# A change to a kernel

A Trainium2 kernel in raw Bass. Each change is traced through the code before it is run; then its result is given, and at the end why.

## The inputs

From the reference program:

~~~python
D_MODEL = 1024
BATCH = 1
SEQ = 512
DEPTH = 2
GRID_W = 64
CTX_LEN = 256
HEAD_DIM = 64
GQA_Q_HEADS = 8
GQA_KV_HEADS = 2
GQA_GROUP = GQA_Q_HEADS // GQA_KV_HEADS
DIFF_HEADS = 4
DIFF_V_DIM = 2 * HEAD_DIM
CONV_CH = 512
CONV_WIDTH = 31
D_FF = -(-8 * D_MODEL // (3 * 256)) * 256
Q_BLOCK = 128
ROPE_THETA = 10000.0
EPS = 1e-6
ATTN_SCALE = HEAD_DIM ** -0.5
GQA_Q_W = GQA_Q_HEADS * HEAD_DIM
GQA_KV_W = GQA_KV_HEADS * HEAD_DIM
DIFF_QK_W = DIFF_HEADS * 2 * HEAD_DIM
DIFF_V_W = DIFF_HEADS * DIFF_V_DIM
CONV_IN_W = 2 * CONV_CH
IN_WIDTHS = (GQA_Q_W, GQA_KV_W, GQA_KV_W, DIFF_QK_W, DIFF_QK_W, DIFF_V_W, CONV_IN_W)
D_IN = sum(IN_WIDTHS)
IN_OFFSETS = tuple(int(v) for v in np.cumsum(IN_WIDTHS)[:-1])
N_BRANCH = 3
kernel_name = "hybrid_gqa_diffattn_conformer_prefix_dit"
~~~

The reference program's inputs, by name, type and shape:

~~~text
x: float32 [1, 512, 1024]
c: float32 [1, 1024]
ctx: float32 [1, 256, 1024]
c_ctx: float32 [1024]
w_mod: float32 [2, 1024, 6144]
b_mod: float32 [2, 6144]
g_norm1: float32 [2, 1024]
w_in: float32 [2, 1024, 3328]
w_gate: float32 [2, 1024, 3072]
b_gate: float32 [2, 3072]
g_q_gqa: float32 [2, 64]
g_k_gqa: float32 [2, 64]
g_q_diff: float32 [2, 64]
g_k_diff: float32 [2, 64]
lambda_q1: float32 [2, 64]
lambda_k1: float32 [2, 64]
lambda_q2: float32 [2, 64]
lambda_k2: float32 [2, 64]
g_subln: float32 [2, 128]
w_dw: float32 [2, 31, 512]
b_dw: float32 [2, 512]
g_conv_ln: float32 [2, 512]
b_conv_ln: float32 [2, 512]
w_a: float32 [2, 512, 1024]
w_b: float32 [2, 512, 1024]
w_c: float32 [2, 512, 1024]
w_out: float32 [2, 1024, 1024]
g_norm2: float32 [2, 1024]
w_ffn_in: float32 [2, 1024, 5632]
w_ffn_out: float32 [2, 2816, 1024]
~~~

## The kernel

This version passes the check below. Parts that the changes do not touch are left out, as marked.

~~~python
from contextlib import ExitStack, contextmanager
import math
import numpy as np
import concourse.bass as bass
from concourse import mybir
F32 = mybir.dt.float32
F32R = mybir.dt.float32r
ALU = mybir.AluOpType
ACT = mybir.ActivationFunctionType
AX_X = mybir.AxisListType.X
P = 128
D = 1024
KC = D // P
DEPTH = 2
LAT, CTX = 512, 256
TOK = LAT + CTX
# ... lines 17 to 20 left out
CONV_CH, TAPS = 512, 31
CC = CONV_CH // P
# ... lines 23 to 27 left out
HEADS = 8
# ... lines 29 to 36 left out
OPENING = [6, 4]
# ... lines 38 to 40 left out
SLOTS, STAGES = 3, 2
EARLY = 4
# ... lines 43 to 47 left out
MOD_GROUP = 256
# ... lines 49 to 52 left out
STREAMS = [2, 2, 2, 1, 1, 1, 1]
# ... lines 54 to 58 left out
TURNED = [0, 1, 2, 6, 3, 4, 5]
RAW_SLOTS = 4
SOON = [SH2, SC2]
# ... lines 62 to 64 left out
V_BMOD = V_C + KC * 2
# ... lines 66 to 69 left out
V_BDW = V_GSUB + DEPTH
# ... lines 71 to 74 left out
K_COS, K_SIN, K_ONES, K_BLOCK, K_ID = 0, LAT, 2 * LAT, 2 * LAT + P, 2 * LAT + 2 * P
# ... lines 76 to 79 left out
    def at(self, name, off=0):
        v = self.n.get(name, 0) + off
        for i, per in self.loops:
            if per.get(name):
                v = i * per[name] + v
        return v
    def pair(self, name, off=0):
        return self.banks[name][self.n.get(name, 0) + off]
    def step(self, name, k=1):
        self.n[name] = self.n.get(name, 0) + k
# ... lines 90 to 97 left out
def merge_order(l):
    half = lambda q, here=True: [("mod", q, None)] if l == 0 and here else []
    order = [("gate", 0, j) for j in range(EARLY)]
    for b in range(2):
        for j in range(KC):
            here = b == 0 and j >= EARLY
            order += half(0, here) + ([("gate", b, j)] if b or j >= EARLY else [])
            order += half(1, here) + [("branch", b, j)]
    order += [("gate", 2, j) for j in AHEAD[l]] + [("gate", 2, 0)]
    for j in range(KC):
        order += ([("gate", 2, j)] if j and j not in AHEAD[l] else []) + [("branch", 2, j)]
    return order
def weight_tiles(upto=None):
    w = []
    for l in range(DEPTH):
        w += [KC * P] * 26
        if l == upto:
            return w
        w += [CC * P if kind == "branch" else KC * P for kind, _, _ in merge_order(l)]
        w += [KC * P] * KC
        for g, (_, n) in enumerate(GROUPS):
            w += [KC * P] * (2 * n) + [n * P] * KC
    return w
# ... lines 121 to 132 left out
def build(nc, xT, vecs, consts, wdw, w_mod, w_in, w_gate, w_br, w_out, w_fi, w_fo, out):
    x_next = nc.dram_tensor("x_next", (P, KC, LAT), F32).ap()
    with ExitStack() as ctx:
# ... lines 136 to 138 left out
        def S(name):
            if name not in sems:
                sems[name] = ctx.enter_context(nc.semaphore("s_" + name))
            return sems[name]
# ... lines 143 to 148 left out
        WHI = sb("WHI", [P, SLOTS, KC * P], F32R)
        WLO = sb("WLO", [P, SLOTS, KC * P], F32R)
        STG = sb("STG", [P, STAGES, KC * P], F32)
        with nc.sbuf_tensor("UNDERX", [P, 4 * TOK], F32), nc.sbuf_tensor("XP", [P, 2 * 6 * 256], F32R) as XP:
            pass
        X = sb("X", [P, KC, TOK], F32)
        M = sb("M", [P, KC * TOK], F32)
        U = sb("U", [P, CC * UW], F32)
        G = sb("G", [P, TOK], F32)
        T = sb("T", [P, TOK], F32)
        R = sb("R", [P, TOK], F32)
        V = sb("V", [P, V_LAM], F32)
        K = sb("K", [P, CONSTS], F32)
        WDW = sb("WDW", [P, DEPTH, CC, 4 * TAPS4], F32)
        MOD = sb("MOD", [P, DEPTH, 6, KC, 2], F32)
        A = sb("A", [P, DEPTH, 2, KC, 2], F32)
        SCX = sb("SCX", [P, 4 * KC + P - 4], F32R)
        NEGLAM = sb("NEGLAM", [P, DEPTH], F32)
        GS = sb("GS", [P, DEPTH], F32)
        EC = sb("EC", [P, 4], F32)
        SC = sb("SC", [P, KC, 2], F32)
        NM = sb("NM", [P, 4], F32)
        L = sb("L", [P, 4], F32)
        RL = sb("RL", [P, 4], F32)
        RLN = sb("RLN", [P, 2], F32)
        v4 = lambda t, o, a, b: t[:, o:o + a * b].rearrange("p (a b) -> p a b", b=b)
        cat = lambda t, k, n=TOK: v4(t, k * n, 1, n)[:, 0, :]
        QB = RB[:, 0:4 * TOK].rearrange("p (b s t) -> p b s t", b=2, s=2)
        KB = RB[:, 4 * TOK:8 * TOK].rearrange("p (b s t) -> p b s t", b=2, s=2)
        VB = RB[:, 8 * TOK:12 * TOK].rearrange("p (b s k d) -> p b s k d", b=2, s=2, k=6)
        PT = RB[:, 12 * TOK:16 * TOK].rearrange("p (s k q) -> p s k q", s=2, k=6)
        PTS = [[PT[:, s] for s in range(2)],
# ... lines 181 to 183 left out
        VGM = RB[:, 8 * TOK:10 * TOK].rearrange("p (k m c) -> p k m c", k=6, m=2)
        pairs = lambda t: t[:, 0:3 * P].rearrange("p (k m d) -> p k m d", k=3, m=2)
        BR = RB[:, :].rearrange("p (s k t) -> p s k t", s=2, k=KC)
# ... lines 187 to 190 left out
        PR = M[:, 0:4 * TOK].rearrange("p (n t) -> p n t", n=4)
# ... lines 192 to 202 left out
        SOON_SUM = [[soon(6), soon(12)], [soon(15), soon(18)]]
        GV = [[t[:, o + D * i:o + D * (i + 1)] for i in range(n)]
# ... lines 205 to 207 left out
        ONES, BLOCK, IDENT = (K[:, o:o + P] for o in (K_ONES, K_BLOCK, K_ID))
        ps = lambda n, w: ctx.enter_context(nc.psum_tensor(n, [P, w], F32))
        acc = [ps("acc0", 512), ps("acc1", 512)]
        aux = [ps("aux0", 512), ps("aux1", 512)]
        sco = [ps("sco0", 1024), ps("sco1", 1024)]
        def n_tok(l):
            return TOK if l == 0 else LAT
        def ranges(l, wide):
            if l == 0:
                return [(0, 384), (384, 384)]
            return [(0, LAT), (LAT, CTX)] if wide else [(0, LAT)]
        def blocks(l):
            return [(0, 0), (256, 0)] + ([(LAT, 4)] if l == 0 else [])
        def qtiles(l):
# ... lines 222 to 227 stand in the diff
        nb = lambda l: len(blocks(l))
        kind_of = lambda j: "gqa" if j < 4 else "diff" if j < HEADS else "gate"
        kv_buffer = lambda j: 0 if j < 4 else (j - 3) % 2
        grouped_pair = lambda item: item[0] < 4 and item[1] % 2
        def attention_items(l):
            return [(j, i, q, k0) for j in range(HEADS) for i, (q, k0, _) in enumerate(qtiles(l))]
        def next_tiles(l, j):
            wide, slim = ranges(l, True), ranges(l, False)
            if j == HEADS:
                return [(f"m{i}", slim) for i in range(EARLY)]
# ... lines 238 to 241 left out
        def slot_ends(l, j):
            fill, done, out, total = slot_steps(l, j), 0, [], OPENING[l] if j == 1 else 0
            ends = [(name, r, r == len(rngs) - 1) for name, rngs in next_tiles(l, j) for r in range(len(rngs))]
            for n in fill:
                total += n
                out.append(ends[done:total // KC])
# ... lines 248 to 253 stand in the diff
            pieces = [len(stream_pieces(0, n_tok(k))) for k in range(DEPTH)]
            return 4 * sum(pieces[:l]) + max(0, j - 4) * pieces[l]
        def qk_count(l, j):
            return 13 * l + (2 + j if j < 4 else 5 + 2 * (j - 3))
        def raws(l, counts, g, i):
            order = [(a, b) for a in range(len(GROUPS)) for b in [("up", f) for f in range(GROUPS[a][1])] + [("down", j) for j in range(KC)]]
            table = {"up": RAW_UP, "down": RAW_DOWN}
            done = sum(table[kind][a][b] for a, (kind, b) in order[:order.index((g, (counts, i)))])
            return range(done, done + table[counts][g][i]) if l == 0 else range(0)
        def raws_upto(tiles):
            ends, done = [], 0
            for a, (_, n) in enumerate(GROUPS):
                for kind, b, w in [("up", f, 2) for f in range(n)] + [("down", j, 1) for j in range(KC)]:
# ... lines 267 to 274 stand in the diff
            return sco[i % 2][:, o:o + 2 * KC].rearrange("p (k s) -> p k s", s=2)
        def paired(l, j):
# ... lines 277 to 279 left out
        def madds(l, b, j):
            return 1 + sum(2 * KC * nr(k) for k in range(l)) + ((b - 1) * KC + j + 1) * nr(l)
        def ahead_store(l, j, a, w):
            if l:
                return X[:, AHEAD[l].index(j), a:a + w]
# ... lines 285 to 290 left out
        def wait_read(eng, c, kind, *backs):
            for back in backs:
                b, n = c.pair(kind, -back)
                eng.wait_ge(S(f"{kind}_free{b}"), n + 2)
# ... lines 295 to 317 left out
        at = {}
        tile_end = []
        tile_width = weight_tiles()
        block = ctx.enter_context(nc.Block())
        @block.sync
        def _(sp):
# ... lines 324 to 423 left out
        def _(pool):
            c = Counts(banks)
            def split(n):
                t = c.at("tile")
                s, g = t % SLOTS, t % STAGES
                for h, (a, w) in enumerate(halves(n)):
                    pool.wait_ge(S("w_hi"), 2 * t + h + 1)
# ... lines 431 to 436 stand in the diff
            nc.gpsimd.memset(WDW[:, :, :, TAPS:4 * TAPS4], 0.0).then_inc(S("wdw_zero"), 1)
            nc.gpsimd.memset(SCX[:, :].bitcast(F32), 0.0).then_inc(S("scx_zero"), 1)
            nc.gpsimd.memset(MOD[:, 1, :, :, :], 0.0).then_inc(S("mod_zero"), 1)
            nc.gpsimd.memset(T[:, :], 0.0).then_inc(S("t_zero"), 1)
# ... lines 441 to 453 stand in the diff
                    if c.at("tile") == hi:
                        pool.wait_ge(S("w_split"), 2 * hi)
                    split(CC * P if kind == "branch" else KC * P)
                for _ in c.repeat(pool, 4, per_out(l)):
                    for s in range(2):
                        split(KC * P)
                for g, (k0, n) in enumerate(GROUPS):
                    for f in range(n):
                        for s in range(2):
                            split(KC * P)
# ... lines 464 to 466 left out
        def _(pe):
# ... lines 468 to 478 left out
            def close_acc(mm, b):
                mm.then_inc(S("acc_full"), 1)
# ... lines 481 to 504 left out
            def tile(kn, moving, rngs, ready=None, between=None, name=None, where=None, gate=False):
                s = c.at("tile") % SLOTS
                where = where or (len(rngs) - 1, kn // 2)
                for n, (a, w) in enumerate(rngs):
                    dst = open_aux() if gate else open_acc()
                    for k in range(kn):
# ... lines 511 to 516 left out
                        mm = product(dst[:, 0:w], WHI[:, s, k * P:(k + 1) * P], WLO[:, s, k * P:(k + 1) * P],
# ... lines 518 to 525 left out
            def tile_pair(rngs, others, ready, name, other, sem="h_ready", lag=0):
# ... lines 527 to 529 left out
                for step in range(KC + lag):
                    for n, k in enumerate((step, step - lag)):
# ... lines 532 to 538 left out
                        for i, (dst, (a, w)) in enumerate(zip(odsts, others) if n else zip(dsts, rngs)):
                            mm = product(dst[:, 0:w], WHI[:, s, k * P:(k + 1) * P], WLO[:, s, k * P:(k + 1) * P],
# ... lines 541 to 556 left out
            def branch_tile(l, b, j, between=None):
                tile(CC, lambda s, k: PAIR[:, HOME[4 * (b % 2) + k], s, :], ranges(l, False), name=(l, b, j, "br"),
                     ready=("bsplit", 8 * l + 4 * b) if b < 2 else ("c_split", CC * l), between=between)
# ... lines 560 to 569 left out
            def tile_chunks(name, rngs):
                s = c.at("tile") % SLOTS
                for n, (a, w) in enumerate(rngs):
                    dst = open_acc()
                    for k in range(KC):
                        if n == 0 and k in (0, KC // 2):
                            wait_half(k // (KC // 2))
                        mm = product(dst[:, 0:w], WHI[:, s, k * P:(k + 1) * P], WLO[:, s, k * P:(k + 1) * P],
# ... lines 578 to 585 left out
            def mod_half(q):
# ... lines 587 to 591 left out
                for k in range(4):
                    if k % 2 == 0:
                        wait_half(k // 2)
                    for w in (WHI, WLO):
                        mm = nc.tensor.matmul(sco[0][:, row:row + MOD_GROUP], SCX[:, 4 * (4 * q + k):4 * (4 * q + k) + P],
                                              w[:, s, k * MOD_GROUP:(k + 1) * MOD_GROUP],
                                              start=(q == k == 0 and w is WHI), stop=(q == 1 and k == 3 and w is WLO))
                mm.then_inc(S("mod_full"), 1)
# ... lines 600 to 603 left out
            def turn_mod():
# ... lines 605 to 609 left out
                for k in range(2):
                    t = nc.tensor.transpose(sco[1][:, 4 * k:4 * k + 4], MROW[g % 2][:, k * P:(k + 1) * P], IDENT[0:4, 0:4])
                t.then_inc(S("mod_turned"), 1)
            def turn_soon(n):
# ... lines 614 to 628 stand in the diff
                                              start=True, stop=True)
# ... lines 630 to 636 stand in the diff
                wait_free("acc", *uses)
                for i in range(2):
                    dst = open_aux()
                    for k in range(3):
                        t = nc.tensor.transpose(dst[:, k * P:(k + 1) * P], XS[:, 1, (3 * i + k) * P:(3 * i + k + 1) * P], IDENT)
                    at[name, i] = c.at("aux")
                    close_aux(t)
            def scores(l, g, j, q, k0):
# ... lines 645 to 648 left out
                for a, w, o in ([(0, LAT, 0), (LAT, CTX, LAT)] if k0 == 0 else [(LAT, CTX, 0)]):
                    for n, (x, y) in enumerate(((0, 0), (0, 1), (1, 0))):
                        for m in range(2):
                            h = slice(m * HEAD, m * HEAD + HEAD)
                            mm = nc.tensor.matmul(sco[m][:, o:o + w], QB[h, j % 2, x, q:q + P], KB[h, kv, y, a:a + w],
                                                  start=n == 0, stop=n == 2)
# ... lines 655 to 663 stand in the diff
                    for n, k in enumerate(part):
                        t = nc.tensor.transpose(dst[:, n * P:(n + 1) * P], PR[:, slot, (k - k0) * P:(k - k0 + 1) * P], IDENT)
                    at[name, i] = c.at("aux")
                    close_aux(t)
            def weigh(name, j, g, k0, turned):
# ... lines 669 to 671 left out
                for k in range(k0, 6):
                    mm = product(dst[:, 0:256], VB[:, kv, 0, k, :], VB[:, kv, 1, k, :],
# ... lines 674 to 676 left out
            def weigh_map(l, g, k0, m):
                wait_free("aux", *(at[(l, e, m), p] for e in (g - 1, g) for p in range(2 if k0 == 0 else 1)))
                dst = open_acc()
                for k in range(k0, 6):
                    for s in range(2):
                        mm = nc.tensor.matmul(dst[:, 0:256], VGM[:, k, m, :], PTS[m][s][:, k, :],
# ... lines 683 to 689 left out
            def attention(l):
                items = attention_items(l)
# ... lines 692 to 696 left out
                def slot(j, s):
                    for _ in range(slot_steps(l, j + 1)[s]):
                        next(chunks)
                    if j + 1 == HEADS:
                        return
                    ends = last_slots(l, j + 1)
                    uses = lambda t: [at[(l, j + 1, t), r] for r in range(len(dict(next_tiles(l, j + 1))[t]))]
                    if s == ends["q"] + 1:
                        head_sums(0, n, (l, j + 1, "qs"), uses("q"))
                    if j + 1 >= 4 and s == ends["k"] + 1:
                        head_sums(1, TOK, (l, j + 1, "ks"), uses("k"))
                    if j + 1 >= 4 and s == ends["v"] + 1:
                        turn_v((l, j + 1, "vt"), uses("v"))
                if l:
                    pe.wait_ge(S("col_sum"), len(LATER))
                scores(l, 0, *items[0][0:1], *items[0][2:4])
                chunks = project(1)
                for _ in range(OPENING[l]):
                    next(chunks)
                for g, (j, i, q, k0) in enumerate(items):
                    if i == 0 and j:
                        chunks = project(j + 1)
# ... lines 719 to 730 stand in the diff
                        wait_free("aux", *(at[(l, 0 if j < 4 else j, "vt"), a] for a in range(2)))
                    if j >= 4 and i % 2:
                        weigh((l, g, "o"), j, g, k0, [at[(l, e, 0), p] for e in (g - 1, g) for p in range(parts(k0))])
                    slot(j, 2 * i + 1)
                    if grouped_pair((j, i)):
                        weigh_map(l, g, k0, 0)
                sub_sums((l, g, "ss"), at[l, g, "o"])
                at["attention", l] = dict(c.n)
            def norm_sums(n, src):
                for a, w in halves(n):
# ... lines 741 to 758 left out
            def first_rows(n):
# ... lines 760 to 762 left out
                for k in range(KC):
                    mm = nc.tensor.matmul(sco[0][0:2, 512 * (n % 2):512 * (n % 2) + MOD_GROUP], SC[:, k, :],
# ... lines 765 to 860 left out
        def _(act):
            c = Counts(banks)
            split = Counts(banks)
# ... lines 864 to 875 left out
            def hi():
                t = split.at("tile")
                if t == len(tile_width):
                    return
                s, g, n = t % SLOTS, t % STAGES, tile_width[t]
                if t >= SLOTS:
                    name, value = tile_end[t - SLOTS]
                    act.wait_ge(S(name), value)
                for h, (a, w) in enumerate(halves(n)):
                    act.wait_ge(S(f"w_load{g}_{h}"), t // STAGES * 16 + 16)
                    nc.scalar.activation(WHI[:, s, a:a + w], STG[:, g, a:a + w], ACT.Copy).then_inc(S("w_hi"), 1)
                split.step("tile")
            def fn(dst, src, f, sem=None, **kw):
                ins = nc.scalar.activation(dst, src, f, **kw)
                if sem:
                    ins.then_inc(S(sem), 1)
# ... lines 892 to 900 left out
            def evac_norm(l, p, use, a, w, g, kind="acc"):
                b = take(use) if kind == "acc" else take_aux(use)
                src = (acc if kind == "acc" else aux)[b][:, 0:w]
                gain = V_GQK + 4 * l + g
                fn(XG[:, p, a:a + w], src, ACT.Identity, scale=V[:, gain:gain + 1], bias=EC[:, 2:3], sem="xgw")
                fn(XS[:, p, a:a + w], src, ACT.Square, sem=f"{kind}_free{b}")
            def norm_factor(name, n, is_q):
# ... lines 908 to 914 stand in the diff
                       bias=EC[:, 1:2] if is_q else EC[:, 0:1], sem=f"aux_free{b}")
                    act.wait_ge(S(f"aux_free{b}"), banks["aux"][u][1] + 2)
# ... lines 917 to 924 left out
            def values_hi(name, kv):
                for i in range(2):
# ... lines 927 to 929 left out
                    else:
                        fn(VB[:, kv, 0, 3 * i:3 * i + 3, :], v4(aux[b], 0, 3, P), ACT.Copy, sem="vhi")
# ... lines 932 to 938 left out
            def exp(m, g, k0):
                slot = 2 * (g % 2) + m
                n = TOK if k0 == 0 else CTX
                act.wait_ge(S(f"max{m}"), c.at(f"sc{m}") + 1)
                fn(PR[:, slot, 0:n], sco[m][:, 0:n], ACT.Exp, bias=NM[:, slot:slot + 1], accum_out=L[:, slot:slot + 1], sem="exp" if m else "exp0")
# ... lines 944 to 948 left out
            def turned_hi(name, dst, col, k0):
                for i in range(2 if k0 == 0 else 1):
# ... lines 951 to 953 left out
                    fn(dst[0][:, kk, col:col + P], v4(aux[b], 0, m, P), ACT.Copy, sem="pth")
            def sub_factor(l, g):
# ... lines 956 to 958 left out
                fn(o, aux[b][:, 0:256], ACT.Ln, scale=1.0 / P, bias=EC[:, 0:1], sem=f"aux_free{b}")
# ... lines 960 to 971 left out
            def conv_bias(l, ch):
                if l == 0:
                    act.wait_ge(S("bsplit"), min(ch + 2, 4) + (ch == 3))
                fn(XC(l, ch), like(l, COS) if l else U[:, 0:conv_width(l)], ACT.Identity, scale=EC[:, 2:3],
                   bias=V[:, V_BDW + CC * l + ch:V_BDW + CC * l + ch + 1], sem="cbias")
# ... lines 977 to 983 stand in the diff
                            a, w = rngs[t][r]
                            i = int(t[1:])
                            if i == r == 0:
                                act.wait_ge(S("qk"), qk_count(l, HEADS - 1))
                                act.wait_ge(S("glu"), glu_count(l, HEADS))
                            evac_gate(l, 0, i, at[(l, j, t), r], MM[:, 4 + i, a:a + w], a, w)
                            if done and i < EARLY - 1:
                                hi()
                        return
                    ends, last = slot_ends(l, j), last_slots(l, j)
# ... lines 994 to 999 left out
                    for t, r, done in ends[s]:
# ... lines 1001 to 1012 left out
                        else:
                            if r == 0:
                                act.wait_ge(S("qk"), qk_count(l, j) - 1)
                            evac_copy(XG[:, 1, a:a + w], u, w)
                            if done:
# ... lines 1018 to 1024 stand in the diff
                    if j >= 4 and s == last["k"] + 1:
                        norm_factor((l, j, "ks"), TOK, False)
# ... lines 1027 to 1030 left out
                for g, (j, i, q, k0) in enumerate(items):
                    after = items[g + 1] if g + 1 < len(items) else None
                    turned_hi((l, g, 0), PTS[0], P * (i % 2), k0)
# ... lines 1034 to 1044 stand in the diff
                    elif i % 2:
                        b = take(at[l, g, "o"])
                        fn(X[:, j, q - P:q + P], acc[b][:, 0:256], ACT.Copy, sem="oraw")
                        fn(OSQ, acc[b][:, 0:256], ACT.Square, sem=f"acc_free{b}")
                    if g and items[g - 1][0] >= 4 and items[g - 1][1] % 2:
                        sub_factor(l, g - 1)
                    if j >= 4:
                        slot(j + 1, 2 * i + 1)
# ... lines 1053 to 1065 left out
            def mod_row():
# ... lines 1067 to 1070 left out
                fn(MROW[g % 2], sco[0][0:4, 512 * (g % 2):512 * (g % 2) + MOD_GROUP], ACT.Copy, sem="mod_row")
# ... lines 1072 to 1076 left out
            def square_out(l, j, n):
                for i in range(nr(l)):
                    kind = "aux" if j else "acc"
# ... lines 1080 to 1332 left out
        def _(dve):
# ... lines 1334 to 1339 left out
            def own(name, ins, k=1):
                ins.then_inc(S(name), 1)
                c.step(name)
                dve.wait_ge(S(name), c.at(name))
            def tt(dst, a, b, op):
                return nc.vector.tensor_tensor(dst, a, b, op)
# ... lines 1346 to 1364 left out
            def normed_lo(dst, p, n):
                c.step("qhi")
                dve.wait_ge(S("qhi"), c.at("qhi"))
                tt(dst[:, 1, 0:n], XG[:, p, 0:n], dst[:, 0, 0:n].bitcast(F32), ALU.subtract).then_inc(S("qk"), 1)
            def values_lo(name, kv):
                for i in range(2):
                    b, _ = banks["aux"][at[name, i]]
# ... lines 1372 to 1377 left out
                    tt(lo, x, h.bitcast(F32), ALU.subtract).then_inc(S(f"aux_free{b}"), 1)
            def maximum(m, g, k0):
                slot = 2 * (g % 2) + m
                n = TOK if k0 == 0 else CTX
                dve.wait_ge(S(f"scored{m}"), c.at(f"sc{m}") + 1)
                nc.vector.tensor_reduce(NM[:, slot:slot + 1], sco[m][:, 0:n], AX_X, ALU.max, negate=True).then_inc(S(f"max{m}"), 1)
                c.step(f"sc{m}")
            def turned_lo(name, dst, col, k0):
                for i in range(2 if k0 == 0 else 1):
                    b, _ = banks["aux"][at[name, i]]
# ... lines 1388 to 1391 left out
                    tt(dst[1][:, kk, col:col + P], v4(aux[b], 0, m, P), dst[0][:, kk, col:col + P].bitcast(F32),
                       ALU.subtract).then_inc(S(f"aux_free{b}"), 1)
            def grouped_sum(l, g, j, q, m):
                b, _ = banks["acc"][at[l, g, "o", m]]
                c.step("glo")
                dve.wait_ge(S("glo"), c.at("glo"))
                rows = slice(m * HEAD, m * HEAD + HEAD)
# ... lines 1399 to 1410 stand in the diff
                dve.wait_ge(S("exp0"), c.at("sc0"))
                own("recip", nc.vector.reciprocal(RL[:, s:s + 1], L[:, s:s + 1]))
                nc.vector.tensor_scalar(PR[:, s, 0:n], PR[:, s, 0:n], RL[:, s:s + 1], None, ALU.mult).then_inc(S("pa"), 1)
                c.step("pa")
                dve.wait_ge(S("exp"), c.at("sc1"))
                own("recip", nc.vector.reciprocal(RL[:, s + 1:s + 2], L[:, s + 1:s + 2]))
                own("rl", tt(RLN[:, g % 2:g % 2 + 1], RL[:, s + 1:s + 2], NEGLAM[:, l:l + 1], ALU.mult))
                dve.wait_ge(S("pa"), c.at("pa"))
                nc.vector.scalar_tensor_tensor(PR[:, s, 0:n], PR[:, s + 1, 0:n], RLN[:, g % 2:g % 2 + 1], PR[:, s, 0:n],
                                               ALU.mult, ALU.add).then_inc(S("pn"), 1)
            def sub_norm(l, g, j, q):
# ... lines 1422 to 1424 left out
                nc.vector.scalar_tensor_tensor(o, o, GS[:, l:l + 1], ORS[:, g // 2 % 2, :], ALU.mult, ALU.mult).then_inc(S("od"), 1)
            def gate_conv(l, ch):
                c.step("sig")
                dve.wait_ge(S("sig"), c.at("sig"))
                for s, o, m in conv_pieces(0, n_tok(l)):
                    u = U[:, ch * UW + PAD + o:ch * UW + PAD + o + m]
                    tt(u, u, XG[:, 1, s:s + m], ALU.mult).then_inc(S("glu"), 1)
            def branch_lo(l, k):
# ... lines 1433 to 1435 left out
                tt(PAIR[:, HOME[k], 1, 0:n], X[:, k, 0:n], PAIR[:, HOME[k], 0, 0:n].bitcast(F32), ALU.subtract).then_inc(S("bsplit"), 1)
# ... lines 1437 to 1459 left out
            def attention(l):
                items = attention_items(l)
                n = n_tok(l)
                def slot(j, s):
                    if j == HEADS:
                        return
                    last = last_slots(l, j)
                    uses = lambda t: [at[(l, j, t), r] for r in range(len(dict(next_tiles(l, j))[t]))]
                    if j >= 4 and s == last["k"] + 1:
                        rope(1, uses("k"))
                    if s == last["q"] + 1:
                        rope(0, uses("q"))
                    if j >= 4 and s == last["k"] + 2:
                        normed(1, TOK)
                    if s == last["q"] + 2:
                        normed(0, n)
                    if j >= 4 and s == last["k"] + 3:
                        normed_lo(KB[:, kv_buffer(j), :, :], 1, TOK)
                    if s == last["q"] + 3:
                        normed_lo(QB[:, j % 2, :, :], 0, n)
                    if j >= 4 and s == last["v"] + 1:
                        values_lo((l, j, "vt"), kv_buffer(j))
                    if j >= 4 and s == last["g"]:
                        gate_conv(l, j - 4)
# ... lines 1484 to 1486 left out
                for g, (j, i, q, k0) in enumerate(items):
                    after = items[g + 1] if g + 1 < len(items) else None
                    if after:
                        maximum(0, g + 1, after[3])
# ... lines 1491 to 1498 stand in the diff
                        gqa_probs(g + 1, after[3])
                    elif after:
# ... lines 1501 to 1506 stand in the diff
                        sub_norm(l, g - 1, items[g - 1][0], items[g - 1][2])
                    front, behind = HEAD_TAPS[l][j][i] if j in HEAD_TAPS[l] else (0, 0)
                    conv_taps(l, front)
                    slot(j + 1, 2 * i + 1)
                    if grouped_pair((j, i)):
                        grouped_sum(l, g, j, q, 0)
                    conv_taps(l, behind)
                    if j == HEADS - 1:
# ... lines 1515 to 1521 left out
            def mod_group(g):
# ... lines 1523 to 1526 left out
                bias = V[:, bass.ds(g * 4 + V_BMOD, 4)].rearrange("p (k s) -> p k s", s=2)
                tt(dst, src[:, :, 0:2], bias, ALU.add).then_inc(S("mod_part"), 1)
                dve.wait_ge(S("mod_part"), c.at("mod"))
                tt(dst, src[:, :, 2:4], dst, ALU.add).then_inc(S("mod_sum"), 1)
            def weigh_raw(i):
                n, k = divmod(i, KC)
                dve.wait_ge(S(f"raw{i % RAW_SLOTS}"), 16 * (i // RAW_SLOTS) + 16)
                if k == 0 and n in (2, 4, 5, 6):
                    dve.wait_ge(S("col_full"), {2: 1, 4: 2, 5: 2, 6: 3}[n])
                w = RAW[i % RAW_SLOTS]
                for u in range(2):
# ... lines 1538 to 1541 left out
                    if k == 0:
                        nc.vector.tensor_scalar(dst, src, gain, None, ALU.mult).then_inc(S("gv"), 1)
                    else:
                        dve.wait_ge(S("gv"), 2 * (i - 1) + u + 1)
                        nc.vector.scalar_tensor_tensor(dst, src, gain, dst, ALU.mult, ALU.add).then_inc(S("gv"), 1)
            def weigh_soon(i):
                n, k = divmod(i, KC)
                slots = SOON_SLOTS[n]
                dve.wait_ge(S(f"soon{n}_{k % slots}"), 16 * (k // slots) + 16)
                for u in range(2):
                    src, dst, gain = SOON_RAW[n][k % slots], SOON_SUM[n][u], SC[:, k, u:u + 1]
                    if k == 0:
                        nc.vector.tensor_scalar(dst, src, gain, None, ALU.mult).then_inc(S("soon_w"), 1)
                    else:
                        dve.wait_ge(S("soon_w"), 2 * (i - 1) + u + 1)
                        nc.vector.scalar_tensor_tensor(dst, src, gain, dst, ALU.mult, ALU.add).then_inc(S("soon_w"), 1)
# ... lines 1558 to 1569 stand in the diff
                dve.wait_ge(S("f_turned"), n + 1)
                tt(MOD1[:, g * 4:g * 4 + 4], sco[1][:, 512 * (n % 2):512 * (n % 2) + 4], V[:, V_BMOD + g * 4:V_BMOD + g * 4 + 4],
                   ALU.add).then_inc(S("f_sum"), 1)
            def first_gain(i):
                ks = slice(2 * i, 2 * i + 2)
                dve.wait_ge(S("f_sum"), 2 * i + 2)
                nc.vector.scalar_tensor_tensor(A[:, 0, 0, ks, :], MOD[:, 0, SC1, ks, :], 1.0, v4(V, V_G, KC, 2)[:, ks, :],
                                               ALU.add, ALU.mult).then_inc(S("f_gain"), 1)
            def gained(l, k, j, n):
                for a, w, s in norm_parts(n):
# ... lines 1580 to 1582 left out
                    nc.vector.scalar_tensor_tensor(MM[:, j, a:a + w], X[:, j, a:a + w], A[:, l, k, j, s:s + 1], R[:, a:a + w],
                                                   ALU.mult, ALU.mult).then_inc(S("ngm"), 1)
            def gained_lo(l, k, j, n):
                pieces = norm_parts(n)
                for i, (a, w, s) in enumerate(pieces):
# ... lines 1588 to 1590 left out
                    nc.vector.scalar_tensor_tensor(H[:, 1, j, a:a + w], MM[:, j, a:a + w], sh, H[:, 0, j, a:a + w].bitcast(F32),
                                                   ALU.add, ALU.subtract).then_inc(S("h_ready" if i == len(pieces) - 1 else "h_part"), 1)
            def norm(l, k, n):
                if (l, k) != (0, 0):
                    dve.wait_ge(S("mod_sum"), c.at("mod") + 1)
                    dve.wait_ge(S("soon_sum"), len(SOON))
                    if l:
                        dve.wait_ge(S("col_sum"), 7 if k else 3)
                    nc.vector.scalar_tensor_tensor(
                        A[:, l, k, :, :], MOD[:, l, SC1 if k == 0 else SC2, :, :], 1.0,
                        v4(V, V_G + (2 * l + k) * KC * 2, KC, 2), ALU.add, ALU.mult).then_inc(S("mod_gain"), 1)
# ... lines 1602 to 1638 left out
            def residual(l, j, rngs, part, paired=False):
                for i, (a, w) in enumerate(rngs):
# ... lines 1641 to 1646 left out
                    kind, src = ("aux", aux[b]) if paired else ("acc", acc[b])
# ... lines 1648 to 1688 left out
            for l in range(DEPTH):
# ... lines 1690 to 1773 left out
                for ch in range(CC):
                    for i, (a, w) in enumerate(conv_halves(l)):
# ... lines 1776 to 1779 left out
                        ins = nc.vector.scalar_tensor_tensor(o, acc[b_][:, 0:w], -1.0 / CONV_CH, o, ALU.mult, ALU.add)
# ... lines 1781 to 1784 left out
                for ch in range(1, CC):
                    dve.wait_ge(S("lsq"), CC * l + ch + 1)
                    ins = tt(US(l, 0), US(l, 0), US(l, ch), ALU.add)
# ... lines 1788 to 1825 left out
                for g, (k0, m) in enumerate(GROUPS):
                    for f in range(m):
                        c.step("acc", nr(l))
                        for i, (a, w) in enumerate(slim):
# ... lines 1830 to 1845 left out
                            ins = tt(BR[:, 1, f, a:a + w], T[:, a:a + w], BR[:, 0, f, a:a + w].bitcast(F32), ALU.subtract)
# ... lines 1847 to 1868 left out
def kernel(**inputs):
# ... lines 1870 to 1922 left out
    ins = {k: nc.dram_tensor("in_" + k, v.shape, F32, kind="ExternalInput").ap() for k, v in arrays.items()}
# ... lines 1924 to 1928 left out
~~~

## The check

Each version is built for the chip and then run in the instruction-level simulator with its race detector on. The run must end, and the outputs must be finite and agree with the reference within bounds. A version can fail by a data race, a semaphore race, a deadlock, NaN or inf, wrong values, a read of memory that it has not written, or a refusal by the build. The simulator fills memory that was never written with NaN and refuses most reads of bytes that still belong to an earlier tile. The race detector takes semaphore waits and drains, with what follows from them, as order. Queue order serves between TensorE's matmuls and transposes, except in the row-tile case below; on another engine it does not order a compute instruction's write after an earlier compute instruction's read, whatever the distance. It also counts as data races, when nothing orders them, two engines on one PSUM bank and 32-partition quadrant, reads included; two matmuls from different row tiles of one tiling mode into one bank and quadrant; and two Pool instructions in which different Q7 cores both read or both write the same 16 partitions, the cores being counted from each operand's start partition. A wait on an engine's compute instruction covers its earlier compute instructions. Most reads of SBUF or PSUM bytes last written under another tensor's name are refused, padding included.

## Change 1, to the kernel above

~~~diff
--- before.py
+++ after.py
@@ -222,6 +222,8 @@
             return [(q, k0, n) for n, (c0, k0) in enumerate(blocks(l)) for q in (c0, c0 + 128)]
         def halves(n):
             return [(0, n // 2), (n // 2, n // 2)]
+        def sum_parts(n):
+            return halves(n) if n == TOK else [(0, n)]
         def norm_parts(n):
             return [(0, LAT, 0), (LAT, CTX, 1)] if n == TOK else [(a, w, 0) for a, w in halves(n)]
         nr = lambda l: len(ranges(l, False))
@@ -248,6 +250,8 @@
                 done = total // KC
             assert done == len(ends) and total == KC * done
             return out
+        def slot_tiles(l, j, s):
+            return sum(done and (j < HEADS or int(t[1:]) < EARLY - 1) for t, _, done in slot_ends(l, j)[s])
         def last_slots(l, j):
             return {name: s for s, ends in enumerate(slot_ends(l, j)) for name, _, last in ends if last}
         def glu_count(l, j):
@@ -267,8 +271,8 @@
                     done += w
                     ends.append((done, raws(0, kind, a, b).stop))
             return max([i for end, i in ends if end + RAW_LAG <= tiles], default=0)
-        def soon_cols(n):
-            return sco[n][:, 512:512 + 2 * KC].rearrange("p (k s) -> p k s", s=2)
+        def turned_whole(n):
+            return TURNED.index(n) < 4
         def turned_cols(n):
             i = TURNED.index(n)
             o = 512 * (i // 2 % 2)
@@ -431,6 +435,25 @@
                     nc.gpsimd.tensor_tensor(WLO[:, s, a:a + w], STG[:, g, a:a + w], WHI[:, s, a:a + w].bitcast(F32),
                                             ALU.subtract).then_inc(S("w_split"), 1)
                 c.step("tile")
+            def scale_probs(g, k0):
+                n = TOK if k0 == 0 else CTX
+                for m in range(2):
+                    s = 2 * (g % 2) + m
+                    c.step("recip")
+                    pool.wait_ge(S("recip"), c.at("recip"))
+                    nc.gpsimd.tensor_scalar(PR[:, s, 0:n], PR[:, s, 0:n], RL[:, s:s + 1], None, ALU.mult).then_inc(S("pg"), 1)
+            def attention(l):
+                items = attention_items(l)
+                for _ in range(len(weight_tiles(l)) - 26 + 4 + SLOTS - c.at("tile")):
+                    split(KC * P)
+                scale_probs(0, 0)
+                for g, (j, i, q, k0) in enumerate(items):
+                    if g + 1 < len(items) and items[g + 1][0] < 4:
+                        scale_probs(g + 1, items[g + 1][3])
+                    for s in (2 * i, 2 * i + 1):
+                        for _ in range(slot_tiles(l, j + 1, s)):
+                            split(KC * P)
+                c.step("recip", 2 * sum(item[0] >= 4 for item in items))
             nc.gpsimd.memset(EC[:, 0:1], EPS).then_inc(S("ec"), 1)
             nc.gpsimd.memset(EC[:, 1:2], HEAD * EPS).then_inc(S("ec"), 1)
             nc.gpsimd.memset(EC[:, 2:3], 0.0).then_inc(S("ec"), 1)
@@ -441,13 +464,16 @@
             pool.wait_ge(S("lam_mul"), 4)
             nc.gpsimd.memset(U[:, :], 0.0).then_inc(S("u_zero"), 1)
             for l in range(DEPTH):
-                for t in range(26):
+                for t in range(4 + SLOTS if l == 0 else 4):
                     split(KC * P)
                     if l and t == 2:
                         pool.wait_ge(S("col_full"), len(LATER))
                         nc.gpsimd.memset(U[:, :], 0.0).then_inc(S("u_zero"), 1)
+                attention(l)
                 lo, hi = near_tiles(l)
-                for kind, _, _ in merge_order(l):
+                while c.at("tile") < len(weight_tiles(l)) + EARLY:
+                    split(KC * P)
+                for kind, _, _ in merge_order(l)[EARLY:]:
                     if lo <= c.at("tile") < hi:
                         c.step("tile")
                         continue
@@ -614,15 +640,23 @@
                 pe.wait_ge(S("soon_w"), 2 * KC * (n + 1))
                 if n == 0:
                     pe.wait_ge(S("mod_sum"), 1 + c.at("turn"))
-                for k in range(KC):
-                    for s in range(2):
-                        mm = nc.tensor.matmul(soon_cols(n)[:, k, s:s + 1], SOON_SUM[n][s][:, k * P:(k + 1) * P], ONES[:, 0:1],
-                                              start=True, stop=True)
-                mm.then_inc(S("soon_full"), 1)
+                else:
+                    pe.wait_ge(S("soon_sum"), n)
+                for s in range(2):
+                    for k in range(KC):
+                        t = nc.tensor.transpose(sco[s][:, k * P:(k + 1) * P], SOON_SUM[n][s][:, k * P:(k + 1) * P], IDENT)
+                t.then_inc(S("soon_full"), 1)
             def turn_cols(n):
                 pe.wait_ge(S("gv"), 2 * KC * (n + 1))
-                if TURNED.index(n) >= 4:
-                    pe.wait_ge(S("col_sum"), TURNED.index(n) - 3)
+                if turned_whole(n):
+                    if TURNED.index(n):
+                        pe.wait_ge(S("col_sum"), TURNED.index(n))
+                    for s in range(STREAMS[n]):
+                        for k in range(KC):
+                            t = nc.tensor.transpose(sco[s][:, k * P:(k + 1) * P], GV[n][s][:, k * P:(k + 1) * P], IDENT)
+                    t.then_inc(S("col_full"), 1)
+                    return
+                pe.wait_ge(S("col_sum"), 4)
                 for k in range(KC):
                     for s in range(STREAMS[n]):
                         mm = nc.tensor.matmul(turned_cols(n)[:, k, s:s + 1], GV[n][s][:, k * P:(k + 1) * P], ONES[:, 0:1],
@@ -630,7 +664,7 @@
                 mm.then_inc(S("col_full"), 1)
             def head_sums(p, n, name, uses, kind="acc"):
                 wait_free(kind, *uses)
-                for i, (a, w) in enumerate(halves(n)):
+                for i, (a, w) in enumerate(sum_parts(n)):
                     at[name, i] = c.at("aux")
                     close_aux(nc.tensor.matmul(open_aux()[:, 0:w], BLOCK, XS[:, p, a:a + w], start=True, stop=True))
             def turn_v(name, uses):
@@ -655,9 +689,9 @@
                             if n == 2 and (k0 or a):
                                 mm.then_inc(S(f"scored{m}"), 1)
                 c.step("sc")
-            def turn_probs(name, slot, k0):
-                c.step("pn")
-                pe.wait_ge(S("pn"), c.at("pn"))
+            def turn_probs(name, slot, k0, ready):
+                c.step(ready)
+                pe.wait_ge(S(ready), c.at(ready))
                 ks = list(range(k0, 6))
                 for i, part in enumerate([ks[0:3], ks[3:6]] if k0 == 0 else [ks]):
                     dst = open_aux()
@@ -719,12 +753,12 @@
                     after = items[g + 1] if g + 1 < len(items) else None
                     if after:
                         scores(l, g + 1, after[0], after[2], after[3])
-                    turn_probs((l, g, 0), 2 * (g % 2), k0)
+                    turn_probs((l, g, 0), 2 * (g % 2), k0, "pg" if j < 4 else "pn")
+                    slot(j, 2 * i)
                     if g and grouped_pair(items[g - 1]):
                         weigh_map(l, g - 1, items[g - 1][3], 1)
-                    slot(j, 2 * i)
                     if j < 4:
-                        turn_probs((l, g, 1), 2 * (g % 2) + 1, k0)
+                        turn_probs((l, g, 1), 2 * (g % 2) + 1, k0, "pg")
                     if g and items[g - 1][0] >= 4 and items[g - 1][1] % 2:
                         sub_sums((l, g - 1, "ss"), at[l, g - 1, "o"])
                     if i == 0:
@@ -908,7 +942,7 @@
                 if c.at("factor"):
                     act.wait_ge(S("y"), c.at("factor"))
                 c.step("factor")
-                for i, (a, w) in enumerate(halves(n)):
+                for i, (a, w) in enumerate(sum_parts(n)):
                     u = at[name, i]
                     b = take_aux(u)
                     fn(R[:, a:a + w], aux[b][:, 0:w], ACT.Ln, scale=1.0 if is_q else 1.0 / HEAD,
@@ -977,7 +1011,7 @@
             def attention(l):
                 items = attention_items(l)
                 n = n_tok(l)
-                def slot(j, s):
+                def slot(j, s, later=False):
                     if j == HEADS:
                         rngs = dict(next_tiles(l, j))
                         for t, r, done in slot_ends(l, j)[s]:
@@ -1018,7 +1052,7 @@
                                 act.wait_ge(S(f"acc_free{banks['acc'][u][0]}"), banks["acc"][u][1] + 2)
                                 fn(XG[:, 1, 0:n], XG[:, 1, 0:n], ACT.Sigmoid, sem="sig")
                                 exp_set()
-                        if done:
+                        if done and not later:
                             hi()
                     if s == last["q"] + 1:
                         norm_factor((l, j, "qs"), n, True)
@@ -1034,11 +1068,13 @@
                     if after:
                         exp(0, g + 1, after[3])
                         exp(1, g + 1, after[3])
+                    slot(j + 1, 2 * i, j < 4)
                     if g and grouped_pair(items[g - 1]):
                         grouped_lo(l, g - 1, items[g - 1][0], items[g - 1][2], 1)
-                    slot(j + 1, 2 * i)
                     if j < 4:
                         turned_hi((l, g, 1), PTS[1], P * (i % 2), k0)
+                        for _ in range(slot_tiles(l, j + 1, 2 * i)):
+                            hi()
                         slot(j + 1, 2 * i + 1)
                         if i % 2:
                             grouped_lo(l, g, j, q, 0)
@@ -1399,12 +1435,11 @@
                 o = X[rows, j, q - P:q + P]
                 tt(o, o, acc[b][rows, 0:256], ALU.add).then_inc(S(f"acc_free{b}"), 1)
             def gqa_probs(g, k0):
-                n = TOK if k0 == 0 else CTX
                 for m in range(2):
                     s = 2 * (g % 2) + m
                     dve.wait_ge(S("exp" if m else "exp0"), c.at("sc0"))
-                    own("recip", nc.vector.reciprocal(RL[:, s:s + 1], L[:, s:s + 1]))
-                    nc.vector.tensor_scalar(PR[:, s, 0:n], PR[:, s, 0:n], RL[:, s:s + 1], None, ALU.mult).then_inc(S("pn"), 1)
+                    nc.vector.reciprocal(RL[:, s:s + 1], L[:, s:s + 1]).then_inc(S("recip"), 1)
+                    c.step("recip")
             def diff_probs(l, g, k0):
                 s = 2 * (g % 2)
                 n = TOK if k0 == 0 else CTX
@@ -1491,8 +1526,6 @@
                     turned_lo((l, g, 0), PTS[0], P * (i % 2), k0)
                     if after:
                         maximum(1, g + 1, after[3])
-                    if g and grouped_pair(items[g - 1]):
-                        grouped_sum(l, g - 1, items[g - 1][0], items[g - 1][2], 1)
                     if j < 4:
                         slot(j + 1, 2 * i)
                     if after and after[0] < 4:
@@ -1501,6 +1534,8 @@
                         diff_probs(l, g + 1, after[3])
                     if j >= 4:
                         slot(j + 1, 2 * i)
+                    if g and grouped_pair(items[g - 1]):
+                        grouped_sum(l, g - 1, items[g - 1][0], items[g - 1][2], 1)
                     if j < 4:
                         turned_lo((l, g, 1), PTS[1], P * (i % 2), k0)
                     if g and items[g - 1][0] >= 4 and items[g - 1][1] % 2:
@@ -1558,12 +1593,22 @@
             def soon_sum(n):
                 dve.wait_ge(S("soon_full"), n + 1)
                 bias = V[:, V_BMOD:V_G].rearrange("p (l a k s) -> p l a k s", l=DEPTH, a=6, s=2)[:, 0, SOON[n], :, :]
-                tt(MOD[:, 0, SOON[n], :, :], soon_cols(n), bias, ALU.add).then_inc(S("soon_sum"), 1)
+                dst = MOD[:, 0, SOON[n], :, :]
+                for s in range(2):
+                    ins = nc.vector.tensor_reduce(dst[:, :, s], v4(sco[s], 0, KC, P), AX_X, ALU.add)
+                    ins.then_inc(S("soon_cols"), 1)
+                dve.wait_ge(S("soon_cols"), 2 * n + 2)
+                tt(dst, dst, bias, ALU.add).then_inc(S("soon_sum"), 1)
             def col_sum(n):
                 l, part = LATER[n]
                 dve.wait_ge(S("col_full"), TURNED.index(n) + 1)
                 dst = MOD[:, l, part, :, 0:STREAMS[n]]
                 bias = V[:, V_BMOD:V_G].rearrange("p (l a k s) -> p l a k s", l=DEPTH, a=6, s=2)[:, l, part, :, 0:STREAMS[n]]
+                if turned_whole(n):
+                    for s in range(STREAMS[n]):
+                        own("col_part", nc.vector.tensor_reduce(dst[:, :, s], v4(sco[s], 0, KC, P), AX_X, ALU.add))
+                    tt(dst, dst, bias, ALU.add).then_inc(S("col_sum"), 1)
+                    return
                 tt(dst, turned_cols(n)[:, :, 0:STREAMS[n]], bias, ALU.add).then_inc(S("col_sum"), 1)
             def first_sum(n):
                 g = first[n]
~~~

### Trace

1. Hunks in order.
- `sum_parts(n)`: halves only for 768 columns, else one part of 512; it touches `aux` banks and `R`.
- `slot_tiles(l, j, s)`: counts weight tiles that end in a slot.
- `soon_cols` becomes `turned_whole` (first four of `TURNED`).
- Pool: new `scale_probs` (`PR`, `RL`, `recip`, new `pg`) and `attention`, which orders `split` calls among the scalings; the 26 free splits become 7 or 4, and the merge loop starts at `[EARLY:]`.
- PE: `turn_soon` and `turn_cols` use transposes into `sco`; `head_sums` uses `sum_parts`; `turn_probs` waits on `pg` or `pn`; `slot` moves before `weigh_map`.
- ACT: `norm_factor` parts; `slot(..., later)` delays `hi()`; `grouped_lo` moves.
- DVE: `gqa_probs` keeps only the reciprocals; `grouped_sum` moves; `soon_sum` and `col_sum` reduce from `sco`.

2. `sum_parts(512)` gives `[(0, 512)]`, 512 fp32 = 2048 bytes. The Trainium skill's PSUM page allows one bank, 2 KiB, per matmul output. `head_sums` and `norm_factor` share the same list, so `at[name, 0]` exists for both. This closes.

3. `turn_soon`/`turn_cols`: eight transposes of 128 columns fill `sco[s]`, 1024 columns; each stays inside a 512-column bank. `tensor_reduce(dst[:, :, s], v4(sco[s], 0, KC, P), AX_X, ALU.add)` sums the 128 source partitions of each column, the value that the matmul with `ONES` gave. Does the next use overwrite before the reduction? `pe.wait_ge(S("soon_sum"), n)` and `pe.wait_ge(S("col_sum"), TURNED.index(n))` hold it. The bias add waits on `soon_cols >= 2n+2`, or uses `own`. This closes on the printed lines; other users of `sco` around these calls are left out.

4. `scale_probs`: Pool reads SBUF only. `exp` writes `PR` and `L`; DVE waits on `exp0`/`exp`, writes `RL` and raises `recip`; Pool waits for `recip`, rewrites `PR` and raises `pg`; PE waits for `pg`. For item 0 the `recip` values are 1, 2 and `pg` 1, 2; item 1 gives 3, 4. After the gqa items, Pool skips `2 * sum(item[0] >= 4 ...)`, which matches the two `own("recip", ...)` per item in `diff_probs`. `pn` is now raised once per diff item and PE steps it once per diff item. The counts agree.

5. Can DVE overwrite `RL[:, s]` of item g-1 for item g+1 while Pool reads it? ACT issues `exp(.., g+1)` after `turned_hi((l, g-1, 1), ...)`, which takes PE transposes that waited for `pg`. DVE waits for that `exp`. The order follows and this closes.

6. Now Pool's in-order queue, a new concern: `split` waits on ACT's `w_hi`, and `hi()` waits for a weight slot: `if t >= SLOTS: name, value = tile_end[t - SLOTS]`. At l = 0 Pool runs `range(4 + SLOTS)`, 7 splits, tiles 0 to 6. In `attention(0)` the extra count is 26 - 26 + 4 + 3 - 7 = 0, then `scale_probs(0, 0)`. So the first scaling waits for the split of tile 6, which waits for `hi` of t = 6, which waits for `tile_end[3]`. Question: does PE finish tile 3 before it needs `pg`?

7. PE in `attention`: `scores(l, 0, ...)`, six `next(chunks)` of `project(1)` (`OPENING[0]` = 6), then for g = 0 `scores` of item 1 and `turn_probs(..., "pg")`, waiting for `pg >= 1`. All later chunks of `project(1)` come from `slot(j, 2 * i)` and `slot(j, 2 * i + 1)` after that wait. A layer 0 tile has 2 ranges of 8 chunks, 16; six do not finish it. So the answer depends on x, the number of tiles of head 0.

8. `next_tiles` for j < HEADS is left out, so x is bounded from printed lines. Head 0 has q, k, v (`qk_count(0, 0)` = 2, and `(l, 0, "vt")`). Heads 1 to 3 have at least q; heads 4 to 7 at least q, k, v, g. That is 3 + 3 + 16 = 22 of 26; four tiles remain, the other half of the conv input. If they go with their g in heads 4 to 7, x = 3 and tile 3 is the q tile of head 1.

9. Case x = 3: PE waits for `pg`, Pool for `w_hi` of tile 6, ACT's `hi` of tile 6 for `tile_end[3]`, and tile 3's last 10 chunks lie behind PE's wait. That is a closed cycle. The old Pool held no link in it, since DVE scaled the probabilities.

10. Does another x escape? Count Pool's splits through layer 0. The slots of heads 1 to 7 give 26 - x, and the gates m0 to m2 give 3 (`int(t[1:]) < EARLY - 1`). Pool ends at 7 + 26 - x + 3 = 36 - x. The following code needs exactly 30: `while c.at("tile") < len(weight_tiles(l)) + EARLY` can only raise the count, and `merge_order(l)[EARLY:]` starts at tile 30.
- x = 3 would give 33; a start of 4 would give 30, so the plain 4 fits x = 3 and the added `SLOTS` does not.
- x = 4 gives 32: tiles 30 and 31 are branch tiles of width 512 (`merge_order(0)[4]` is `("branch", 0, 0)`), yet Pool splits them as 1024. Its first half then covers columns 0 to 511 after waiting only for ACT's first 256, a race on `WHI`. In layer 1 the surplus also makes Pool wait for tiles past `len(tile_width)`, which `hi` never makes.
- x = 5 gives 31, with the same kind of surplus.
- x = 7 gives 29, which the `while` repairs, but the opening chunk of tile 7 needs a split that stands after `scale_probs(1)`; that needs `scores` of item 1, behind that chunk on PE. This is again a cycle.
- x = 6 alone gives 30 with the opening tile split in time; it needs three of the four conv tiles in head 0.

11. ACT's `later` path: `slot(j + 1, 2 * i, j < 4)` skips `hi()` and then calls it `slot_tiles(l, j + 1, 2 * i)` times after `turned_hi((l, g, 1), ...)`. The count is kept. The delayed `hi` stands behind PE's second `turn_probs`, which needs `pg` of the same item; Pool has issued that before those splits. No further cycle is found here.

12. Ranking: the split of tile 6 before `scale_probs(0, 0)` closes a cycle on every schedule if head 0 holds the three tiles q, k, v, the most natural reading. The seven-tile reading closes another cycle, and the four- or five-tile readings give a surplus of splits, a race or a hang. The data path of the scaling itself is ordered. The forecast is a deadlock at the first attention item. The deciding lines of `next_tiles` are left out, so some doubt stays.

Verdict before the run: it deadlocks (chance of passing: 23 in 100).

### Result

The version failed with a data race.

~~~text
RaceCondition: Single-core race (core 0)
READ(STG) without proper synchronization with prior op WRITE(STG) that updates s_w_load0_1 to 256, but this READ only waited on s_w_load0_1 >= 240. The prior op is SDMA packets on HWDGE queue of SP (qSPDynamicHW) engines 0,1,2,3,4,5,6,7,8,9,10,11,12,13,14,15 (#75 on engine 0).
Prior Instruction I-185 :  SP DMACopy wait:S[s_w_split]>=58 out=[dt.float32@STG_set+256:[[2048, 128], [1, 256]]] in=[dt.float32@in_w_br_set+256:[[512, 128], [1, 256]]] queue=qSPDynamicHW mode=Copy oob_is_err=True cce_op=AluOpType.bypass single_packet=False ant_dge_precooked=True  update:S[s_w_load0_1]+=16
Current Instruction I-1712 :  PL TensorTensor wait:S[s_w_hi]>=61 out=[dt.float32r@WLO_set:[[3072, 128], [1, 512]]] in=[dt.float32@STG_set:[[2048, 128], [1, 512]], dt.float32@WHI_set:[[3072, 128], [1, 512]]] op=AluOpType.subtract  update:S[s_w_split]++1
~~~

## Trying a fix

Step 10 found this surplus: `s_w_hi>=61` is Pool's first half of tile 30, 512 columns wide; its `STG` read lacks `s_w_load0_1>=256`. The repair tried here leaves tile 30 to the merge loop; dropping head 8 from `slot_tiles` does that, since `while` refills to 30.

~~~diff
--- before.py
+++ after.py
@@ -252,5 +252,5 @@
             return out
         def slot_tiles(l, j, s):
-            return sum(done and (j < HEADS or int(t[1:]) < EARLY - 1) for t, _, done in slot_ends(l, j)[s])
+            return sum(done for _, _, done in slot_ends(l, j)[s]) if j < HEADS else 0
         def last_slots(l, j):
             return {name: s for s, ends in enumerate(slot_ends(l, j)) for name, _, last in ends if last}
~~~

If head 0 holds four tiles, which is likely, Pool leaves attention at 29, the `while` raises it to 30 and the merge loop gives tiles 30 and 31 their 512 columns. No scaling follows in the diff heads, so the order of splits stays. ACT asks `slot_tiles` only for heads up to 4. The left-out `near_tiles` and the transposes into whole `sco` tensors, reached later, could still hide a second fault. Chance of passing: 72 in 100.

The patched version passed the check.

The run confirms that Pool's surplus splits in head 8 caused the race; the patched version was not run on a chip. The patch cures the fault: tiles 30 and 31 now fall to the merge loop, which picks the width by kind. The order of Pool's instructions stays, as no scaling of Pool's stands among those splits. The four tiles of head 0 are a guess at left-out lines. No run tested the transposes or moved slots alone.

## Why change 1 failed

ACT converts tile t in halves of `tile_width[t]`, so Pool's wait on `w_hi` covers only half of that width. Before the change the merge loop took each width from `kind`, so both engines cut alike. A chip would be exposed too: the Trainium skill's DMA page says data has landed only at the full semaphore count. `WLO` columns 256 to 511 could be formed from stale bytes.

The trace in hindsight. Step 8 set head 0 to three tiles by a guess that the spare conv tiles "go with their g in heads 4 to 7", and step 9 built a deadlock on it. The patched version keeps `range(4 + SLOTS if l == 0 else 4)` before `scale_probs(0, 0)` and runs, so that cycle does not exist.

Step 10 had the real fault in its four-tile and five-tile cases, but named `WHI` alone, where the reported pair is on `STG`; step 12 ranked those cases below the deadlock and forecast the wrong failure.

ACT's printed code and the start of Pool's loop together point to four tiles, though the lines that start `hi()` off are left out. `hi()` can run `SLOTS` tiles ahead through `tile_end[t - SLOTS]`, and the gate slots call it for `i < EARLY - 1`. At that lead the call that goes with gate 2, tile 28, converts tile 31, so a Pool loop that mirrors those calls runs into the branch tiles. Pool's count of 36 - x reaches tile 31 only for x = 4, and the start of 4 + `SLOTS` fits that: four finished tiles plus three ahead. Step 10 instead read `SLOTS` as a surplus.

To carry over. When splits move into a loop that mirrors a prefetching producer, work out from the producer's lookahead the last tile the loop reaches, and check that each split uses that tile's own width and that the following loop resumes at the tile reached.
